# A change to a kernel

A Trainium2 kernel in Tile for eight cores. Each change is traced through the code before it is run; then its result is given, and at the end why.

## The inputs

From the reference program:

~~~python
D_MODEL = 2048
BATCH = 1
SEQ = 256
DEPTH = 1
GLA_HEADS = 4
GLA_KW = D_MODEL // 2
GLA_VW = D_MODEL
GLA_DK = GLA_KW // GLA_HEADS
GLA_DV = GLA_VW // GLA_HEADS
GATE_RANK = 16
GATE_NORM = 16.0
CHUNK = 64
CONV_W = D_MODEL
CONV_K = 3
FFN_HIDDEN = 4 * D_MODEL
EPS = 1e-6
_WIDTHS = (GLA_KW, GLA_KW, GLA_VW, GLA_VW, GATE_RANK, CONV_W, CONV_W, CONV_W, D_MODEL, D_MODEL)
IN_COLS = GLA_KW * 2 + GLA_VW * 2 + GATE_RANK + CONV_W * 3 + D_MODEL * 2
HEAD_DIM = 64
MIX_WIDTH = D_MODEL
N_HEADS_A = (MIX_WIDTH // 2) // HEAD_DIM
N_HEADS_B = (MIX_WIDTH // 2) // HEAD_DIM
WIDTH_A = N_HEADS_A * HEAD_DIM
WIDTH_B = N_HEADS_B * HEAD_DIM
IN_WIDTH = 4 * WIDTH_A + 4 * WIDTH_B
DILATED_CONFIGS = ((128, 1), (512, 4), (2048, 16))
NUM_BUCKETS = 32
T5_MAX_DISTANCE = 1024
GRID_W = 64
NA_ROWS = 8
NA_COLS = 16
NA_COL_BLOCKS = GRID_W // NA_COLS
NA_KEY_COLS = 2 * NA_COLS
DEEPNORM_ALPHA = (2.0 * DEPTH) ** 0.25
DEEPNORM_BETA = (8.0 * DEPTH) ** -0.25
LN_EPS = 1e-5
def setup_float32(seed=0):
    out = dict(first_inputs(seed))
    for name, value in second_inputs(seed + 1).items():
        if name != "x":
            out[name + "_2"] = value
    return out
def setup_float32(seed=0):
    import zlib
    import numpy as np
    out = dict(_drawn_inputs(seed))
    spreads = {}
    factors = {'b_gate': 8.0,
     'g_gla_norm': 8.0,
     'g_ffn': 3.442,
     'g_final': 2.777,
     't5_bias_2': 8.0,
     'na_rpb_2': 5.137,
     'ln_bias_2': 2.84}
    for name, (base, spread) in spreads.items():
        noise = np.random.default_rng([zlib.crc32(name.encode()), seed]).standard_normal(out[name].shape)
        drawn = base * np.exp(spread * noise) if base else spread * noise
        out[name] = jnp.asarray(drawn.astype(out[name].dtype))
    for name, factor in factors.items():
        out[name] = (out[name] * factor).astype(out[name].dtype)
    return out
def setup_inputs():
    return {k: jnp.asarray(v).astype(jnp.bfloat16) for k, v in setup_float32(0).items()}
~~~

## The kernel

This version passes the check below. Parts that the changes do not touch are left out, as marked.

~~~python
from contextlib import ExitStack
import numpy as np
import ml_dtypes
from concourse import mybir
import concourse.bass as bass
BF = mybir.dt.bfloat16
F32 = mybir.dt.float32
U8 = mybir.dt.uint8
U16 = mybir.dt.uint16
AF = mybir.ActivationFunctionType
OP = mybir.AluOpType
AX = mybir.AxisListType
ALL = ("core_a", "core_b", "hbm")
PAIR = ("core_a", "core_b")
GROUPS = [list(range(8))]
EPS = 1e-6
LN_EPS = 1e-5
# ... lines 18 to 24 stand in the diff
        "b_gate": (None, PAIR),
        "g_gla_norm": (None, "hbm"),
        "w_gla_out": (None, None, ALL),
        "conv_w": (None, None, ALL),
        "w_conv_out": (None, None, ALL),
        "w_o": (None, None, ALL),
        "g_ffn": (None, ALL),
        "w_ffn_up": (None, None, ALL),
        "w_ffn_down": (None, ALL, None),
        "g_final": (ALL,),
# ... lines 35 to 40 stand in the diff
    large = 8 + (np.log(np.maximum(n, 1) / 8) / np.log(1024 / 8) * 8).astype(np.int64)
    large = np.minimum(large, 15)
    return (rel > 0).astype(np.int64) * 16 + np.where(n < 8, n, large)
def _tables():
    d = np.arange(512) - 255
    onehot = np.zeros((32, 512), np.float32)
    onehot[_t5_buckets(d), np.arange(512)] = 1.0
    onehot[:, 511] = 0.0
# ... lines 49 to 54 left out
    st = np.clip(qc - 8, 0, 48)
# ... lines 56 to 58 left out
    sel = np.zeros((2, 128, 2), np.float32)
# ... lines 60 to 62 left out
def kernel(tc, ins, outs):
# ... lines 64 to 66 left out
    c_onehot = nc.inline_tensor(onehot_np.astype(bf16), name="c_onehot")
    c_mask = nc.inline_tensor(mask_np, name="c_mask")
    c_sel = nc.inline_tensor(sel_np, name="c_sel")
    c_ident = nc.inline_tensor(np.eye(128, dtype=np.float32).astype(bf16), name="c_ident")
    causal = (np.arange(128)[:, None] <= np.arange(128)[None, :])
    c_causal = nc.inline_tensor(causal.astype(np.uint8), name="c_causal")
    pair_np = np.zeros((8, 8, 128), np.float32)
# ... lines 74 to 80 stand in the diff
    p4 = pid % 4
    x = ins["x"]
# ... lines 83 to 88 stand in the diff
        ep = ctx.enter_context(tc.sbuf_pool(name="ep", bufs=1))
        dp = ctx.enter_context(tc.tile_pool(name="dp", bufs=1, space=bass.MemoryType.DRAM))
        pp = ctx.enter_context(tc.psum_pool(name="pp", bufs=1))
        def psum(tag="mm", bufs=3, dt=F32, w=512):
            return pp.tile([128, w], dt, name=tag, tag=tag, bufs=bufs)
        psum_tr = lambda: psum("tr", 2, BF, 1024)
        psum_g = lambda: psum("gla", 2)
        psum_s = lambda: psum("st", 1)
        def ev(nm, shape, dt=BF):
            return ep.tile(shape, dt, name=nm)
        bufs = [ep.tile([128, 4096], BF, name=f"rx{i}") for i in range(4)]
        class Rx:
            def __init__(self, buf, lo, n, shape):
                self.flat = buf[:, lo:lo + n]
                self.v = self.flat.rearrange("p (r c) -> p r c", r=8)
                self.v4 = None if shape is None else self.flat.rearrange("p (r e t) -> p r e t", r=8, e=2)
                self.k3 = None if shape is None else self.flat.rearrange("p (k t) -> p k t", k=16)
        half = lambda i, h: Rx(bufs[i], h * 2048, 2048, True)
        cev, oev = Rx(bufs[0], 0, 4096, True), Rx(bufs[1], 0, 4096, True)
        mev = [half(2, h) for h in range(2)]
# ... lines 109 to 121 stand in the diff
            sm = sem_of[id(dst)]
            inc = cc.remote_dma_broadcast_einops(dst_ap, src_ap, remote_sem=sm, **kw)
            cc.wait_inc(sm, inc, acquire=[dst.flat if isinstance(dst, Rx) else dst[:]])
        def gather(dst, src_ap):
            exchange(dst, dst.v if isinstance(dst, Rx) else dst[:], src_ap, repeat="R p f -> S p R f")
        def gather_row(dst, src_ap):
            exchange(dst, dst[:], src_ap, repeat="R p f -> S (R p) f")
        flat = lambda t: t[:].rearrange("p a b -> p (a b)")
        ident = cp.tile([128, 128], BF, name="ident")
        nc.scalar.dma_start(out=ident[:], in_=c_ident[:])
        xt = ap.tile([128, 2, 2048], BF, name="xt", tag="A")
        for hh in range(2):
            for tb in range(2):
                nc.sync.dma_start(out=xt[:, tb, hh * 1024:(hh + 1) * 1024],
                                  in_=x[0, tb * 128:(tb + 1) * 128, hh * 1024:(hh + 1) * 1024])
        prow = cp.tile([32, 128], BF, name="prow")
        nc.vector.memset(prow[:], 0.0)
        rows = lambda a: a.rearrange("(k p) -> k p", p=128)
        nc.scalar.dma_start(out=prow[0:16, :], in_=rows(ins["g_mix"][0]))
        nc.scalar.dma_start(out=prow[16:18, :], in_=rows(ins["b_gate"][0]))
        nc.scalar.dma_start(out=prow[18:20, :], in_=rows(ins["g_gla_norm"][0]))
# ... lines 143 to 176 stand in the diff
        wga = wcols("wga", w_in, pid * 256 + 12304)
# ... lines 178 to 195 stand in the diff
        dn_v = kview(ins["w_ffn_down"][0])
        dnv = lambda t: t[:].rearrange("p (k a) b -> p k (a b)", k=2)
        wdn = [wload(f"wdn{j}", lambda i, j=j: dn_v[:, 2 * j + i, :], lambda t, i: dnv(t)[:, i, :]) for j in range(4)]
# ... lines 199 to 208 stand in the diff
        epst = cp.tile([128, 2], F32, name="epst")
        nc.gpsimd.memset(epst[:, 0:1], EPS)
        nc.gpsimd.memset(epst[:, 1:2], LN_EPS)
        ones = cp.tile([128, 128], F32, name="ones")
        nc.gpsimd.memset(ones[:], 1.0)
        onesc = cp.tile([128, 1], BF, name="onesc")
# ... lines 215 to 227 left out
        hT = ap.tile([128, 16, T], BF, name="hT", tag="H")
        for kk in range(4):
            tp = psum_tr()
# ... lines 231 to 235 left out
            for k4 in range(4):
                k = kk * 4 + k4
                src = tp[:, k4 * 256:k4 * 256 + 256]
# ... lines 239 to 243 left out
        rs0 = cp.tile([128, 2], F32, name="rs0")
# ... lines 245 to 250 left out
        for tb in range(2):
            nc.vector.tensor_scalar(dg[:, tb, :], ident[:], rs0[:, tb:tb + 1], None, OP.mult)
        rps = psum_s()
        nc.tensor.matmul(rps[:, 0:T], lhsT=ones[:], rhs=flat(dg), start=True, stop=True)
        rbx = ap.tile([128, 3, T], F32, name="rbx")
        nc.vector.tensor_copy(rbx[:, 0, :], rps[:, 0:T])
        nc.vector.tensor_scalar(rbx[:, 1, :], rps[:, 0:T], 1.0 / 16, None, OP.mult)
# ... lines 258 to 288 stand in the diff
        for j in range(2):
            b = par[:, 16 + j:17 + j]
            nc.scalar.activation(za[:, j, :], zps[:, j * T:(j + 1) * T], AF.Abs, bias=b)
            nc.vector.tensor_scalar(zm[:, j, :], zps[:, j * T:(j + 1) * T], b, 0.0, OP.add, OP.min)
        nc.scalar.activation(flat(za), flat(za), AF.Exp, scale=-1.0)
        nc.scalar.activation(flat(za), flat(za), AF.Ln, bias=1.0)
        nc.vector.tensor_sub(zm[:], zm[:], za[:])
        for j in range(2):
# ... lines 297 to 303 stand in the diff
            nb = T // (2 * m)
            cv, dv = blocks(cum[:], m), blocks(dif[:, l], m)
            ref = cv[:, :, m - 1:m].to_broadcast([128, 2 * nb, m])
            nc.vector.tensor_sub(dv[:, :, 0:m], ref, cv[:, :, 0:m])
            nc.vector.tensor_sub(dv[:, :, m:2 * m], cv[:, :, m:2 * m], ref)
        cv, dv = blocks(cum[:], 16), blocks(dif[:, 3], 16)
        nc.vector.tensor_sub(dv, cv, cv[:, :, 15:16].to_broadcast([128, 16, 32]))
# ... lines 311 to 315 left out
        kT = ap.tile([128, 2, T], F32, name="kT", tag="kT")
        ps = psum()
        proj_f(wk, ps)
        nc.vector.tensor_mul(kT[:], v3(ps), rb2d(0))
        qT = ap.tile([128, 2, T], F32, name="qT", tag="qT")
        ps = psum()
# ... lines 322 to 327 left out
        nc.vector.tensor_mul(X[:, 3], fac[:, 3], qT[:])
        nc.vector.tensor_mul(X[:, 4], fac[:, 4], kT[:])
        ps = psum()
        proj_f(wr, ps)
        rt = ap.tile([128, 2, T], F32, name="rt", tag="z1")
        nc.vector.tensor_mul(rt[:], v3(ps), rb2d(0))
        rg = ap.tile([128, 2, T], F32, name="rg", tag="z2")
# ... lines 335 to 341 stand in the diff
            nc.tensor.matmul(sps[:, 256:384], lhsT=X[:, 0, j, 0:128], rhs=X[:, 0, j, 128:256], start=j == 0, stop=j == 1)
        nc.vector.tensor_copy(ST[:, 0, 128:256], sps[:, 256:384])
        sps = psum_g()
        for b in range(2):
            o = b * 128
            nc.tensor.matmul(sps[:, o:o + 128], lhsT=zero[:, 0:128], rhs=zero[:, 0:128], start=True, stop=False, skip_group_check=True)
            for j in range(2):
                nc.tensor.matmul(sps[0:64, o + 64:o + 128], lhsT=X[:, 1, j, o:o + 64], rhs=X[:, 1, j, o + 64:o + 128],
                                 start=False, stop=False, skip_group_check=True)
                for i in range(2):
                    s0 = 64 * i
                    nc.tensor.matmul(sps[s0:s0 + 32, o + s0 + 32:o + s0 + 64], lhsT=X[:, 2, j, o + s0:o + s0 + 32],
                                     rhs=X[:, 2, j, o + s0 + 32:o + s0 + 64], start=False, stop=False, skip_group_check=True,
                                     tile_position=(0, s0))
                for i in range(4):
                    s0 = 32 * i
                    nc.tensor.matmul(sps[s0:s0 + 32, o + s0:o + s0 + 32], lhsT=X[:, 4, j, o + s0:o + s0 + 32],
                                     rhs=X[:, 3, j, o + s0:o + s0 + 32], start=False, stop=(j == 1 and i == 3), skip_group_check=True,
# ... lines 360 to 370 stand in the diff
            sp = psum_s()
            for e in range(2):
                nc.tensor.matmul(sp[0:1, 0:n], lhsT=onesc[:], rhs=sq[:, e, :], start=e == 0, stop=e == 1)
            row = ep.tile([1, n], F32, name=nm)
            nc.scalar.copy(row[:], sp[0:1, 0:n])
            return row
        def rstd_bcast(rev, lhs, n, width, nm, expo=-0.5):
            sp = psum_s()
            nc.tensor.matmul(sp[:, 0:width], lhsT=lhs, rhs=rev[:], start=True, stop=True)
            out = ap.tile([128, width], F32, name=nm)
# ... lines 381 to 392 stand in the diff
        proj_f(wcx, ps)
        nc.vector.tensor_mul(pc[:, :, 2:T + 2], v3(ps), ccs[:])
        u = ap.tile([128, 2, T], F32, name="u", tag="z3")
        for e in range(2):
            w = lambda j: par[:, 24 + 2 * j + e:25 + 2 * j + e]
            nc.vector.tensor_scalar(u[:, e, :], pc[:, e, 0:T], w(0), None, OP.mult)
# ... lines 399 to 415 stand in the diff
            nc.vector.tensor_mul(sg[:], v3(ps), rb2d(0))
            sigmoid(flat(sg), flat(sg))
        xoT = ap.tile([128, 2, T], F32, name="xoT")
        xog = ap.tile([128, 2, T], F32, name="xog")
        tp = psum_tr()
        for e in range(2):
            for tb in range(2):
                nc.tensor.transpose(tp[:, e * 256 + tb * 128:e * 256 + tb * 128 + 128],
                                    xo[:, tb, e * 128:(e + 1) * 128], ident[:])
        nc.scalar.copy(flat(xoT), tp[:, 0:512])
        for e in range(2):
            nc.scalar.activation(xog[:, e, :], xoT[:, e, :], AF.Copy, scale=par[:, 20 + e:21 + e])
        vec = cp.tile([4, 512], BF, name="vec")
        bps = psum_g()
# ... lines 430 to 449 stand in the diff
            ps = psum()
            pv = ps[:].rearrange("p (a e t) -> p a e t", a=2, e=2)
            for a, (wt, src) in enumerate(((wco, cev), (wgo, oev))):
                for e in range(2):
                    for k in range(16):
                        nc.tensor.matmul(pv[:, a, e, :], lhsT=wt[:, k, e * 128:(e + 1) * 128], rhs=k3(src)[:, k, hs],
                                         start=k == 0, stop=k == 15)
            mb = ap.tile([128, 2, 128], F32, name="mb", tag="mb", bufs=2)
            ma = ap.tile([128, 2, 128], F32, name="ma", tag="ma", bufs=2)
            msend = ep.tile([128, 2, 128], BF, name=f"msend{h}")
            nc.vector.tensor_mul(mb[:], pv[:, 0], sgb[:, :, hs])
            for e in range(2):
# ... lines 462 to 478 stand in the diff
            nc.scalar.activation(x1q[:, :, hs], x1[:, :, hs], AF.Square)
        x1row = stat_row(x1q, T, "x1row")
        gather_row(x1row_ev, x1row[:])
        for e in range(2):
            nc.scalar.activation(x1g[:, e, :], x1[:, e, :], AF.Copy, scale=par[:, 22 + e:23 + e])
        hid_all = ap.tile([128, 2, 8, 128], BF, name="hid_all", tag="X")
        hid = [hid_all[:, h] for h in range(2)]
        for h in range(2):
            for m in range(4):
# ... lines 488 to 514 stand in the diff
            hs = slice(h * 128, h * 128 + 128)
            ps = psum_g()
            for r in range(8):
                nc.tensor.matmul(ps[:, 0:T], lhsT=ident[:], rhs=fev[h].v[:, r], start=r == 0, stop=r == 7)
            for e in range(2):
                nc.vector.scalar_tensor_tensor(x2s[h][:, e, :], ps[:, e * 128:(e + 1) * 128], par[:, 22 + e:23 + e], x1g[:, e, hs], OP.mult, OP.add)
# ... lines 521 to 543 stand in the diff
            rb_h[h] = rstd_bcast(x2row_ev[h], ones[0:8, :], 2048, 128, f"rb{h}")
            sp = psum_s()
            nc.tensor.matmul(sp[:, 0:1], lhsT=x2row_ev[h][:], rhs=ones[0:8, 0:1], start=True, stop=True)
            nc.scalar.activation(rbt[:, h:h + 1], sp[:, 0:1], AF.Ln, scale=1.0 / 2048, bias=epst[:, 0:1])
            nc.scalar.activation(rbt[:, h:h + 1], rbt[:, h:h + 1], AF.Exp, scale=-0.5)
        def proj2_v(h):
            ps = psum()
            for k in range(16):
                nc.tensor.matmul(ps[:, 0:T], lhsT=k3(x2ev[h])[:, k, :], rhs=w2vv[:, k, :], start=k == 0, stop=k == 15)
            nc.scalar.activation(v2[:, h, :], ps[:, 0:T], AF.Copy, scale=rbt[:, h:h + 1])
        def gate2(h):
# ... lines 555 to 655 stand in the diff
~~~

## The check

Each version is built for the chip and then run in the instruction-level simulator with its race detector on. The run must end, and the outputs must be finite and agree with the reference within bounds. A version can fail by a data race, a semaphore race, a deadlock, NaN or inf, wrong values, a read of memory that it has not written, or a refusal by the build. The simulator fills memory that was never written with NaN and refuses most reads of bytes that still belong to an earlier tile. Tile gives a tile its slot at its first write; tiles of one tag take their slots in the order in which the code first writes them, while other ready work may be reordered; a deadlock over slots is found when the kernel is built.

## Change 1, to the kernel above

~~~diff
--- before.py
+++ after.py
@@ -18,7 +18,7 @@
 ALPHA = 2.0 ** 0.25
 NEG = -1e30
 T = 256
-NW = 6
+NW = 9
 def input_shard_spec():
     return {
         "w_gate_up": (None, None, PAIR),
@@ -35,6 +35,8 @@
         "w_out_2": (None, None, ALL),
         "t5_bias_2": (None, ("core_b", "hbm")),
         "na_rpb_2": (None, ("core_b", "hbm"), None, None),
+        "ln_gain_2": (None, ALL),
+        "ln_bias_2": (None, ALL),
     }
 def _t5_buckets(rel):
     n = np.abs(rel)
@@ -74,7 +76,7 @@
     for c in range(8):
         pair_np[c, (c // 2) * 2:(c // 2) * 2 + 2, :] = 1.0
     c_pair = nc.inline_tensor(pair_np, name="c_pair")
-    c_rowsel = nc.inline_tensor(np.repeat(np.eye(4, dtype=np.float32), 128, axis=1).astype(bf16), name="c_rowsel")
+    c_anti = nc.inline_tensor(np.eye(128, dtype=np.float32)[::-1].astype(bf16), name="c_anti")
     pid = nc.sync.partition_id()
     head = pid // 2
     blk = pid // 4
@@ -83,6 +85,7 @@
     w_in = ins["w_in"][0].rearrange("(k p) n -> p k n", p=128)
     kview = lambda a: a.rearrange("(k p) n -> p k n", p=128)
     with ExitStack() as ctx:
+        ctx.enter_context(tc.manual_schedule(engines={mybir.EngineType.PE, mybir.EngineType.SP, mybir.EngineType.Pool}))
         wp = ctx.enter_context(tc.sbuf_pool(name="wp", bufs=1))
         cp = ctx.enter_context(tc.sbuf_pool(name="cp", bufs=1))
         ap = ctx.enter_context(tc.sbuf_pool(name="ap", bufs=1))
@@ -109,13 +112,14 @@
         x1ev = [half(3, h) for h in range(2)]
         fev = [half(0, h) for h in range(2)]
         x2ev = [half(1, h) for h in range(2)]
-        yev = [Rx(bufs[2], e * 2048, 2048, None) for e in range(2)]
-        zev = [ev(f"zev{h}", [128, 8, T + 4], U16) for h in range(2)]
+        yev = [half(2, h) for h in range(2)]
+        zev = [half(3, h) for h in range(2)]
+        zst_ev = [ev(f"zst_ev{h}", [128, 8, 2], F32) for h in range(2)]
         orow_ev = ev("orow_ev", [8, T], F32)
         x1row_ev = ev("x1row_ev", [8, T], F32)
         x2row_ev = [ev(f"x2row_ev{h}", [8, 128], F32) for h in range(2)]
-        others = [*zev, orow_ev, x1row_ev, *x2row_ev]
-        every = [cev, oev, *mev, *x1ev, *fev, *x2ev, *yev, *others]
+        others = [*zst_ev, orow_ev, x1row_ev, *x2row_ev]
+        every = [cev, oev, *mev, *x1ev, *fev, *x2ev, *yev, *zev, *others]
         cc = ctx.enter_context(tc.collective(replica_groups=GROUPS, shared_outs=[t[:] for t in bufs + others], sems=len(every)))
         sem_of = {id(t): sm for t, sm in zip(every, cc.sems)}
         def exchange(dst, dst_ap, src_ap, **kw):
@@ -143,34 +147,44 @@
         nc.scalar.dma_start(out=prow[20:22, :], in_=rows(ins["g_ffn"][0]))
         nc.scalar.dma_start(out=prow[22:24, :], in_=rows(ins["g_final"]))
         nc.scalar.dma_start(out=prow[24:30, :], in_=ins["conv_w"][0].rearrange("j (k p) -> (j k) p", p=128))
+        loads, marks = {}, {}
         def wload(nm, src, dst=None):
             t = wp.tile([128, 16, T], BF, name=nm, tag="w", bufs=NW)
-            for i in range(2):
-                if dst is None:
-                    nc.sync.dma_start(out=t[:, 8 * i:8 * i + 8, :], in_=src(i))
-                else:
-                    nc.sync.dma_start(out=dst(t, i), in_=src(i))
+            loads[nm] = [nc.sync.dma_start(out=t[:, 8 * i:8 * i + 8, :] if dst is None else dst(t, i), in_=src(i)) for i in range(2)]
             return t
+        def load_after(nm, part, ins):
+            tc.add_manual_dep(loads[nm][part].ins, ins.ins.name,
+                              mybir.DependencyInfo(mybir.DependencyClass.Sync, mybir.DependencyReason.DATA), reason="load pacing")
         def wcols(nm, view, off):
             return wload(nm, lambda i: view[:, 8 * i:8 * i + 8, bass.ds(off, T)])
         def wfull(nm, view):
             return wload(nm, lambda i: view[:, 8 * i:8 * i + 8, :])
-        wv = wcols("wv", w_in, pid * 256 + 2048)
         wlr = cp.tile([128, 16, 16], BF, name="wlr")
         nc.sync.dma_start(out=wlr[:], in_=w_in[:, :, 6144:6160])
+        wv = wcols("wv", w_in, pid * 256 + 2048)
         wgu = cp.tile([16, T], BF, name="wgu")
         nc.scalar.dma_start(out=wgu[:], in_=ins["w_gate_up"][0])
         causm = cp.tile([128, 128], U8, name="causm")
         nc.scalar.dma_start(out=causm[:], in_=c_causal[:])
+        onehot = cp.tile([32, 512], BF, name="onehot")
+        nc.scalar.dma_start(out=onehot[:], in_=c_onehot[:])
+        t5 = cp.tile([32, 4], BF, name="t5")
+        nc.scalar.dma_start(out=t5[:], in_=ins["t5_bias_2"][:, :])
+        vb = cp.tile([4, 512], BF, name="vb")
+        nc.vector.memset(vb[:], 0.0)
+        nc.scalar.dma_start(out=vb[:, 48:496].rearrange("h (j c) -> h j c", c=64)[:, :, 0:31], in_=ins["na_rpb_2"][0, :, 4:11, :])
+        anti = cp.tile([128, 128], BF, name="anti")
+        nc.scalar.dma_start(out=anti[:], in_=c_anti[:])
         wk = wcols("wk", w_in, head * 256 + 1024)
         wq = wcols("wq", w_in, head * 256)
-        xo = ap.tile([128, 2, T], BF, name="xo")
-        for tb in range(2):
-            nc.sync.dma_start(out=xo[:, tb, :], in_=x[0, tb * 128:(tb + 1) * 128, bass.ds(pid * 256, T)])
+        wr = wcols("wr", w_in, pid * 256 + 4096)
         sel = cp.tile([128, 2], F32, name="sel")
+        nc.sync.dma_start(out=sel[:], in_=c_sel[bass.ds(blk, 1), :, :].rearrange("o p c -> (o p) c"))
         pairsel = cp.tile([8, 128], F32, name="pairsel")
         nc.sync.dma_start(out=pairsel[:], in_=c_pair[bass.ds(pid, 1), :, :].rearrange("o p c -> (o p) c"))
-        wr = wcols("wr", w_in, pid * 256 + 4096)
+        xo = ap.tile([128, 2, T], BF, name="xo", tag="xo")
+        for tb in range(2):
+            nc.sync.dma_start(out=xo[:, tb, :], in_=x[0, tb * 128:(tb + 1) * 128, bass.ds(pid * 256, T)])
         wcc = wcols("wcc", w_in, pid * 256 + 8208)
         wcx = wcols("wcx", w_in, pid * 256 + 10256)
         wcb = wcols("wcb", w_in, pid * 256 + 6160)
@@ -178,18 +192,6 @@
         wgb = wcols("wgb", w_in, pid * 256 + 14352)
         wco = wfull("wco", kview(ins["w_conv_out"][0]))
         wgo = wfull("wgo", kview(ins["w_gla_out"][0]))
-        nc.sync.dma_start(out=sel[:], in_=c_sel[bass.ds(blk, 1), :, :].rearrange("o p c -> (o p) c"))
-        onehot = cp.tile([32, 512], BF, name="onehot")
-        nc.sync.dma_start(out=onehot[:], in_=c_onehot[:])
-        t5 = cp.tile([32, 4], BF, name="t5")
-        nc.sync.dma_start(out=t5[:], in_=ins["t5_bias_2"][:, :])
-        vb = cp.tile([4, 512], BF, name="vb")
-        nc.vector.memset(vb[:], 0.0)
-        nc.sync.dma_start(out=vb[:, 48:496].rearrange("h (j c) -> h j c", c=64)[:, :, 0:31], in_=ins["na_rpb_2"][0, :, 4:11, :])
-        rowsel = cp.tile([4, 512], BF, name="rowsel")
-        nc.sync.dma_start(out=rowsel[:], in_=c_rowsel[:])
-        maskt = cp.tile([128, 2, T], F32, name="maskt")
-        nc.sync.dma_start(out=maskt[:], in_=c_mask[bass.ds(blk, 1), :, :, :].rearrange("o p t c -> (o p) t c"))
         wo = wfull("wo", kview(ins["w_o"][0]))
         up_v = kview(ins["w_ffn_up"][0])
         wup = [wfull(f"wup{i}", up_v[:, :, i * 256:(i + 1) * 256]) for i in range(4)]
@@ -199,10 +201,12 @@
         w2v = kview(ins["w_in_2"][0])
         w2 = [wcols(f"w2{i}", w2v, blk * 4096 + p4 * 256 + i * 1024) for i in (1, 0, 2, 3)]
         w2k, w2q, w2vv, w2g = w2
+        maskt = cp.tile([128, 2, T], F32, name="maskt")
+        nc.sync.dma_start(out=maskt[:], in_=c_mask[bass.ds(blk, 1), :, :, :].rearrange("o p t c -> (o p) t c"))
         wout = wfull("wout", kview(ins["w_out_2"][0]))
-        lnp = wp.tile([128, 2, 2048], BF, name="lnp", tag="w", bufs=NW)
-        nc.sync.dma_start(out=lnp[:, 0, :], in_=ins["ln_gain_2"][0:1, :].to_broadcast([128, 2048]))
-        nc.sync.dma_start(out=lnp[:, 1, :], in_=ins["ln_bias_2"][0:1, :].to_broadcast([128, 2048]))
+        lnp = cp.tile([128, 2, T], BF, name="lnp")
+        nc.sync.dma_start(out=lnp[:, 0, :], in_=ins["ln_gain_2"][0:1, :].to_broadcast([128, T]))
+        nc.sync.dma_start(out=lnp[:, 1, :], in_=ins["ln_bias_2"][0:1, :].to_broadcast([128, T]))
         nc.scalar.preload_act_table_set("natural_log_exp_and_others")
         zero = cp.tile([128, 256], BF, name="zero")
         nc.vector.memset(zero[:], 0.0)
@@ -258,31 +262,34 @@
         nc.vector.tensor_mul(rbx[:, 2, :], rbx[:, 0, :], rbx[:, 0, :])
         rb2d = lambda i, n=2: rbx[:, i, :].unsqueeze(1).to_broadcast([128, n, T])
         v3 = lambda ps, n=2: ps[:].rearrange("p (j t) -> p j t", j=n)
-        def proj_f(wt, ps):
-            for e in range(2):
+        def proj_f(wt, ps, es=(0, 1)):
+            for e in es:
                 for k in range(16):
                     nc.tensor.matmul(ps[:, e * T:(e + 1) * T], lhsT=wt[:, k, e * 128:(e + 1) * 128], rhs=hT[:, k, :],
                                      start=k == 0, stop=k == 15)
         vt = ap.tile([128, 2, T], BF, name="vt", tag="vt")
         lrt = ap.tile([128, 2, 16], BF, name="lrt")
-        for tb in range(2):
-            ps = psum()
-            for k in range(16):
-                nc.tensor.matmul(ps[:, 0:T], lhsT=hT[:, k, tb * 128:(tb + 1) * 128], rhs=wv[:, k, :], start=k == 0, stop=k == 15)
-            nc.scalar.activation(vt[:, tb, :], ps[:, 0:T], AF.Copy, scale=rs0[:, tb:tb + 1])
-        ps = psum()
+        ps = psum_g()
         for tb in range(2):
             for k in range(16):
                 nc.tensor.matmul(ps[:, tb * 16:tb * 16 + 16], lhsT=hT[:, k, tb * 128:(tb + 1) * 128], rhs=wlr[:, k, :], start=k == 0, stop=k == 15)
             nc.scalar.activation(lrt[:, tb, :], ps[:, tb * 16:tb * 16 + 16], AF.Copy, scale=rs0[:, tb:tb + 1])
-        tp = psum_tr()
-        lrT = ap.tile([16, T], BF, name="lrT")
-        for tb in range(2):
-            nc.tensor.transpose(tp[0:16, tb * 128:(tb + 1) * 128], lrt[:, tb, :], ident[:])
-        nc.vector.tensor_copy(lrT[:], tp[0:16, 0:T])
+        vps = [psum(), psum()]
+        for kh in range(2):
+            for tb in range(2):
+                for k in range(8 * kh, 8 * kh + 8):
+                    nc.tensor.matmul(vps[tb][:, 0:T], lhsT=hT[:, k, tb * 128:(tb + 1) * 128], rhs=wv[:, k, :], start=k == 0, stop=k == 15)
+            if kh == 0:
+                tp = psum_tr()
+                lrT = ap.tile([16, T], BF, name="lrT")
+                for tb in range(2):
+                    nc.tensor.transpose(tp[0:16, tb * 128:(tb + 1) * 128], lrt[:, tb, :], ident[:])
+                nc.vector.tensor_copy(lrT[:], tp[0:16, 0:T])
         zps = psum_g()
         for j in range(2):
             nc.tensor.matmul(zps[:, j * T:(j + 1) * T], lhsT=wgu[:, j * 128:(j + 1) * 128], rhs=lrT[:], start=True, stop=True)
+        for tb in range(2):
+            nc.scalar.activation(vt[:, tb, :], vps[tb][:, 0:T], AF.Copy, scale=rs0[:, tb:tb + 1])
         za = ap.tile([128, 2, T], F32, name="za", tag="z1")
         zm = ap.tile([128, 2, T], F32, name="zm", tag="z2")
         cum = ap.tile([128, 2, T], F32, name="cum", tag="z3")
@@ -297,7 +304,7 @@
             nc.vector.tensor_tensor_scan(cum[:, j, :], ones[:, 0:1].to_broadcast([128, T]), zm[:, j, :], 0.0, OP.mult, OP.add)
         LV = (128, 64, 32)
         dif = ap.tile([128, 5, 2, T], F32, name="dif", tag="C")
-        fac = ap.tile([128, 5, 2, T], F32, name="fac", tag="F")
+        fac = dif
         X = ap.tile([128, 5, 2, T], BF, name="X", tag="X")
         blocks = lambda t, m: t.rearrange("p j (n s) -> p (j n) s", s=2 * m)
         for l, m in enumerate(LV):
@@ -335,7 +342,7 @@
         sigmoid(flat(rg), flat(rt))
         for e in range(2):
             nc.vector.scalar_tensor_tensor(rg[:, e, :], rg[:, e, :], par[:, 18 + e:19 + e], rt[:, e, :], OP.mult, OP.mult)
-        ST = ap.tile([128, 2, T], BF, name="ST")
+        ST = ap.tile([128, 2, T], BF, name="ST", tag="ST")
         nc.gpsimd.memset(ST[:], 0.0)
         sps = psum_g()
         for j in range(2):
@@ -360,11 +367,13 @@
                                      tile_position=(0, s0))
         for b in range(2):
             nc.vector.copy_predicated(ST[:, b, b * 128:b * 128 + 128], causm[:], sps[:, b * 128:b * 128 + 128])
+        ccps = psum()
+        proj_f(wcc, ccps, (0,))
         ops = psum_g()
         for e in range(2):
             nc.tensor.matmul(ops[:, e * T:(e + 1) * T], lhsT=vt[:, 0, e * 128:(e + 1) * 128], rhs=ST[:, 0, :], start=True, stop=False, skip_group_check=True)
             nc.tensor.matmul(ops[:, e * T + 128:(e + 1) * T], lhsT=vt[:, 1, e * 128:(e + 1) * 128], rhs=ST[:, 1, 128:256], start=False, stop=True, skip_group_check=True)
-        osq = ap.tile([128, 2, T], BF, name="osq")
+        osq = ap.tile([128, 2, T], BF, name="osq", tag="osq")
         nc.scalar.activation(flat(osq), ops[:], AF.Square)
         nc.vector.tensor_mul(flat(rg), ops[:], flat(rg))
         def stat_row(sq, n, nm):
@@ -381,12 +390,11 @@
             nc.scalar.activation(out[:], sp[:, 0:width], AF.Ln, scale=1.0 / n, bias=epst[:, 0:1])
             nc.scalar.activation(out[:], out[:], AF.Exp, scale=expo)
             return out
+        proj_f(wcc, ccps, (1,))
+        ccs = ap.tile([128, 2, T], F32, name="ccs", tag="z1")
+        nc.vector.tensor_mul(ccs[:], v3(ccps), rb2d(2))
         orow = stat_row(osq, T, "orow")
         gather_row(orow_ev, orow[:])
-        ps = psum()
-        proj_f(wcc, ps)
-        ccs = ap.tile([128, 2, T], F32, name="ccs", tag="z1")
-        nc.vector.tensor_mul(ccs[:], v3(ps), rb2d(2))
         pc = ap.tile([128, 2, T + 2], F32, name="pc")
         nc.gpsimd.memset(pc[:], 0.0)
         ps = psum()
@@ -399,17 +407,18 @@
             nc.vector.scalar_tensor_tensor(u[:, e, :], pc[:, e, 1:T + 1], w(1), u[:, e, :], OP.mult, OP.add)
             nc.vector.scalar_tensor_tensor(u[:, e, :], pc[:, e, 2:T + 2], w(2), u[:, e, :], OP.mult, OP.add)
         nc.vector.tensor_mul(u[:], u[:], rb2d(0))
+        csend = ep.tile([128, 2, T], BF, name="csend")
+        ps = psum()
+        proj_f(wcb, ps, (0,))
         orb = rstd_bcast(orow_ev, pairsel[:], 512, T, "orb")
         osend = ep.tile([128, 2, T], BF, name="osend")
         nc.vector.tensor_mul(osend[:], rg[:], orb[:].unsqueeze(1).to_broadcast([128, 2, T]))
         gather(oev, flat(osend))
-        csend = ep.tile([128, 2, T], BF, name="csend")
-        ps = psum()
-        proj_f(wcb, ps)
+        proj_f(wcb, ps, (1,))
         nc.vector.tensor_mul(flat(csend), ps[:], flat(u))
         gather(cev, flat(csend))
-        sga = ap.tile([128, 2, T], F32, name="sga")
-        sgb = ap.tile([128, 2, T], F32, name="sgb")
+        sga = ap.tile([128, 2, T], F32, name="sga", tag="sga")
+        sgb = ap.tile([128, 2, T], F32, name="sgb", tag="sgb")
         for wt, sg in ((wga, sga), (wgb, sgb)):
             ps = psum()
             proj_f(wt, ps)
@@ -430,20 +439,12 @@
         nc.tensor.matmul(bps[0:4, :], lhsT=t5[:], rhs=onehot[:], start=True, stop=True)
         nc.vector.tensor_scalar(vb[:], vb[:], sel[0:4, 1:2], None, OP.mult)
         nc.vector.scalar_tensor_tensor(vec[:], bps[0:4, :], sel[0:4, 0:1], vb[:], OP.mult, OP.add)
-        dvec = dp.tile([4, 128, 512], BF, name="dvec")
-        vrep = ap.tile([128, 4, 512], BF, name="vrep", tag="X")
-        for h in range(4):
-            bps = psum_g()
-            nc.tensor.matmul(bps[:], lhsT=rowsel[:, h * 128:(h + 1) * 128], rhs=vec[:], start=True, stop=True)
-            nc.scalar.copy(vrep[:, h, :], bps[:])
-        nc.scalar.dma_start(out=dvec[:].rearrange("h p i -> p h i"), in_=vrep[:])
-        toep = ap.tile([128, 2, 4, T], BF, name="toep", tag="F")
+        dvec = dp.tile([4, 512], BF, name="dvec")
+        nc.scalar.dma_start(out=dvec[:], in_=vec[:])
+        toep = ap.tile([128, 2, 4, T], BF, name="toep")
         for tb in range(2):
             base = dvec[:]
-            nc.scalar.dma_start(out=toep[:, tb], in_=bass.AP(tensor=base.tensor, offset=base.offset + 255 - tb * 128, ap=[[511, 128], [128 * 512, 4], [1, T]]))
-        bias = ap.tile([128, 2, 4, T], F32, name="bias", tag="C")
-        for tb in range(2):
-            nc.gpsimd.tensor_tensor(bias[:, tb], toep[:, tb], maskt[:, tb, :].unsqueeze(1).to_broadcast([128, 4, T]), OP.add)
+            nc.scalar.dma_start(out=toep[:, tb], in_=bass.AP(tensor=base.tensor, offset=base.offset + 128 - tb * 128, ap=[[1, 128], [512, 4], [1, T]]))
         k3 = lambda t: t.k3
         for h in range(2):
             hs = slice(h * 128, h * 128 + 128)
@@ -462,17 +463,18 @@
                 nc.vector.tensor_mul(ma[:, e, :], pv[:, 1, e, :], sga[:, e, hs])
                 nc.vector.tensor_add(msend[:, e, :], ma[:, e, :], mb[:, e, :])
             gather(mev[h], flat(msend))
-        x1 = ap.tile([128, 2, T], F32, name="x1")
-        x1g = ap.tile([128, 2, T], F32, name="x1g")
-        x1q = ap.tile([128, 2, T], BF, name="x1q")
+        x1 = ap.tile([128, 2, T], F32, name="x1", tag="z1")
+        x1g = ap.tile([128, 2, T], F32, name="x1g", tag="qT")
+        x1q = ap.tile([128, 2, T], BF, name="x1q", tag="ST")
         for h in range(2):
             hs = slice(h * 128, h * 128 + 128)
             ps = psum()
             x1s = ep.tile([128, 2, 128], BF, name=f"x1s{h}")
             for e in range(2):
                 for k in range(16):
-                    nc.tensor.matmul(ps[:, e * 128:(e + 1) * 128], lhsT=wo[:, k, e * 128:(e + 1) * 128], rhs=k3(mev[h])[:, k, :],
-                                     start=k == 0, stop=k == 15)
+                    mm = nc.tensor.matmul(ps[:, e * 128:(e + 1) * 128], lhsT=wo[:, k, e * 128:(e + 1) * 128], rhs=k3(mev[h])[:, k, :],
+                                          start=k == 0, stop=k == 15)
+                    marks.setdefault(f"wo{h}", mm)
                 nc.vector.scalar_tensor_tensor(x1s[:, e, :], ps[:, e * 128:(e + 1) * 128], par[:, 20 + e:21 + e], xog[:, e, hs], OP.mult, OP.add)
             gather(x1ev[h], flat(x1s))
             nc.vector.tensor_add(x1[:, :, hs], v3(ps, 4)[:, 0:2, :], xoT[:, :, hs])
@@ -488,27 +490,31 @@
                 ps = psum()
                 for e in range(2):
                     for k in range(16):
-                        nc.tensor.matmul(ps[:, e * 128:(e + 1) * 128], lhsT=wup[m][:, k, e * 128:(e + 1) * 128], rhs=k3(x1ev[h])[:, k, :],
-                                         start=k == 0, stop=k == 15)
+                        mm = nc.tensor.matmul(ps[:, e * 128:(e + 1) * 128], lhsT=wup[m][:, k, e * 128:(e + 1) * 128], rhs=k3(x1ev[h])[:, k, :],
+                                              start=k == 0, stop=k == 15)
+                        marks.setdefault(f"up{h}{m}", mm)
                 rl = ap.tile([128, T], F32, name="rl", tag="rl", bufs=2)
                 nc.scalar.activation(rl[:], ps[:, 0:T], AF.Relu)
                 nc.vector.tensor_mul(hid[h][:, 2 * m:2 * m + 2, :].rearrange("p a b -> p (a b)"), rl[:], rl[:])
             if h == 0:
                 rb2 = rstd_bcast(x1row_ev, ones[0:8, :], 2048, T, "rb2", -1.0)
-        x2 = ap.tile([128, 2, T], F32, name="x2")
+        load_after("wup3", 0, marks["wo0"])
+        load_after("wup3", 1, marks["wo1"])
+        load_after("wdn0", 0, marks["up00"])
+        x2 = ap.tile([128, 2, T], F32, name="x2", tag="kT")
         x2q = [ap.tile([128, 2, 128], BF, name=f"x2q{h}") for h in range(2)]
         x2s = [ep.tile([128, 2, 128], BF, name=f"x2s{h}") for h in range(2)]
         fs_all = ap.tile([128, 2, 16, 128], BF, name="fs_all", tag="H")
-        for h in range(2):
+        def down(h, c4):
             hs = slice(h * 128, h * 128 + 128)
-            for c4 in range(4):
-                ps = psum()
-                for c in range(4):
-                    cc_ = c4 * 4 + c
-                    for k in range(8):
-                        nc.tensor.matmul(ps[:, c * 128:(c + 1) * 128], lhsT=dnv(wdn[k // 2])[:, k % 2, cc_ * 128:(cc_ + 1) * 128],
-                                         rhs=hid[h][:, k, :], start=k == 0, stop=k == 7)
-                nc.vector.tensor_mul(fs_all[:, h, c4 * 4:c4 * 4 + 4, :], v3(ps, 4), rb2[:, hs].unsqueeze(1).to_broadcast([128, 4, 128]))
+            ps = psum()
+            for c in range(4):
+                cc_ = c4 * 4 + c
+                for k in range(8):
+                    nc.tensor.matmul(ps[:, c * 128:(c + 1) * 128], lhsT=dnv(wdn[k // 2])[:, k % 2, cc_ * 128:(cc_ + 1) * 128],
+                                     rhs=hid[h][:, k, :], start=k == 0, stop=k == 7)
+            nc.vector.tensor_mul(fs_all[:, h, c4 * 4:c4 * 4 + 4, :], v3(ps, 4), rb2[:, hs].unsqueeze(1).to_broadcast([128, 4, 128]))
+        def send_down(h):
             exchange(fev[h], fev[h].v, fs_all[:, h].rearrange("p (s e) t -> p s (e t)", e=2),
                      rearrange="R p S f -> S p R f")
         def reduce_x2(h):
@@ -521,23 +527,26 @@
             gather(x2ev[h], flat(x2s[h]))
             nc.vector.tensor_add(x2[:, :, hs], v3(ps, 4)[:, 0:2, :], x1[:, :, hs])
             nc.scalar.activation(x2q[h][:], x2[:, :, hs], AF.Square)
+        def x2_stat(h):
             row = stat_row(x2q[h], 128, f"x2row{h}")
             gather_row(x2row_ev[h], row[:])
-        k2 = ap.tile([128, 2, T], BF, name="k2")
-        q2 = ap.tile([128, 2, T], BF, name="q2")
-        v2 = ap.tile([128, 2, T], BF, name="v2")
-        g2 = ap.tile([128, 2, T], F32, name="g2")
-        sg2 = ap.tile([128, 2, T], F32, name="sg2")
-        uo = ap.tile([128, 2, T], F32, name="uo")
+        k2 = ap.tile([128, 2, T], BF, name="k2", tag="vt")
+        q2 = ap.tile([128, 2, T], BF, name="q2", tag="xo")
+        v2 = ap.tile([128, 2, T], BF, name="v2", tag="osq")
+        g2 = ap.tile([128, 2, T], F32, name="g2", tag="z2")
+        sg2 = ap.tile([128, 2, T], F32, name="sg2", tag="sgb")
+        uo = ap.tile([128, 2, T], F32, name="uo", tag="sga")
         rbt = ap.tile([128, 2], F32, name="rbt")
         rba = ap.tile([128, 2], F32, name="rba")
         rb_h = [None, None]
-        def proj2_f(wt, h, dst, sc):
+        def proj2_f(wt, h, dst, sc, st=None):
             ps = psum()
             for e in range(2):
                 for k in range(16):
                     nc.tensor.matmul(ps[:, e * 128:(e + 1) * 128], lhsT=wt[:, k, e * 128:(e + 1) * 128], rhs=k3(x2ev[h])[:, k, :],
                                      start=k == 0, stop=k == 15)
+            if st is not None:
+                stats2(st)
             hs = slice(h * 128, h * 128 + 128)
             nc.vector.scalar_tensor_tensor(dst[:, :, hs], v3(ps, 4)[:, 0:2, :], sc, rb_h[h][:].unsqueeze(1).to_broadcast([128, 2, 128]), OP.mult, OP.mult)
         def stats2(h):
@@ -555,101 +564,106 @@
             hs = slice(h * 128, h * 128 + 128)
             proj2_f(w2g, h, g2, 1.0)
             sigmoid(sg2[:, :, hs], g2[:, :, hs])
-            nc.gpsimd.tensor_mul(sg2[:, :, hs], sg2[:, :, hs], g2[:, :, hs])
+            nc.vector.tensor_mul(sg2[:, :, hs], sg2[:, :, hs], g2[:, :, hs])
         def residual(h):
             tp = psum_tr()
             for e in range(2):
                 nc.tensor.transpose(tp[:, e * 128:e * 128 + 128], x2s[h][:, e, :], ident[:])
             nc.vector.tensor_scalar(uo[:, h, :], tp[:, 0:256], rbt[:, h:h + 1], ALPHA, OP.mult, OP.mult)
+        for c4 in range(4):
+            down(0, c4)
+        send_down(0)
+        down(1, 0)
+        down(1, 1)
         reduce_x2(0)
-        stats2(0)
-        proj2_f(w2k, 0, k2, 1.0)
+        down(1, 2)
+        x2_stat(0)
+        down(1, 3)
+        send_down(1)
+        proj2_f(w2k, 0, k2, 1.0, 0)
         proj2_f(w2q, 0, q2, 0.125)
+        reduce_x2(1)
         proj2_v(0)
-        reduce_x2(1)
+        x2_stat(1)
         gate2(0)
         residual(0)
-        stats2(1)
-        proj2_f(w2k, 1, k2, 1.0)
+        proj2_f(w2k, 1, k2, 1.0, 1)
+        S = ap.tile([128, 2, 4, T], F32, name="S", tag="A")
+        mx = ap.tile([128, 2, 4], F32, name="mx")
+        sm = ap.tile([128, 2, 4], F32, name="sm")
+        Pm = ap.tile([128, 2, 4, T], BF, name="Pm", tag="C")
+        PT = ap.tile([128, 2, 4, T], BF, name="PT", tag="X")
+        ysend = [ep.tile([128, 2, 128], BF, name=f"ysend{tb}") for tb in range(2)]
+        def scores(tb):
+            for pr in range(2):
+                ps = psum_g()
+                for i in range(2):
+                    hd = pr * 2 + i
+                    b0 = i * 64
+                    o = ps[:, i * T:(i + 1) * T]
+                    nc.tensor.matmul(o, lhsT=anti[:], rhs=toep[:, tb, hd, :], start=True, stop=False)
+                    nc.tensor.matmul(o, lhsT=q2[b0:b0 + 64, pr, tb * 128:(tb + 1) * 128], rhs=k2[b0:b0 + 64, pr, :], start=False, stop=True)
+                for i in range(2):
+                    hd = pr * 2 + i
+                    nc.vector.tensor_tensor_reduce(S[:, tb, hd, :], ps[:, i * T:(i + 1) * T], maskt[:, tb, :], -1.0, 3e38,
+                                                   OP.add, OP.min, mx[:, tb, hd:hd + 1])
+                    nc.scalar.activation(Pm[:, tb, hd, :], S[:, tb, hd, :], AF.Exp, scale=-1.0, bias=mx[:, tb, hd:hd + 1],
+                                         accum_out=sm[:, tb, hd:hd + 1])
+            nc.vector.reciprocal(sm[:, tb, :], sm[:, tb, :])
+            for hd in range(4):
+                nc.vector.tensor_scalar(Pm[:, tb, hd, :], Pm[:, tb, hd, :], sm[:, tb, hd:hd + 1], None, OP.mult)
+        def attend(tb):
+            tp = psum_tr()
+            for hd in range(4):
+                for kb in range(2):
+                    nc.tensor.transpose(tp[:, hd * 256 + kb * 128:hd * 256 + kb * 128 + 128], Pm[:, tb, hd, kb * 128:(kb + 1) * 128], ident[:])
+            pt = PT[:, tb].rearrange("p h c -> p (h c)")
+            nc.scalar.copy(pt[:, 0:512], tp[:, 0:512])
+            nc.vector.tensor_copy(pt[:, 512:1024], tp[:, 512:1024])
+            ps = psum()
+            for hd in range(4):
+                r0 = (hd % 2) * 64
+                e = hd // 2
+                for kb in range(2):
+                    nc.tensor.matmul(ps[r0:r0 + 64, e * 128:(e + 1) * 128], lhsT=v2[:, kb, hd * 64:(hd + 1) * 64], rhs=PT[:, tb, hd, kb * 128:(kb + 1) * 128],
+                                     start=kb == 0, stop=kb == 1, tile_position=(0, r0), skip_group_check=True)
+            nc.vector.tensor_mul(ysend[tb][:], v3(ps, 4)[:, 0:2, :], sg2[:, :, tb * 128:(tb + 1) * 128])
+            gather(yev[tb], flat(ysend[tb]))
+        scores(0)
         proj2_f(w2q, 1, q2, 0.125)
-        S = ap.tile([128, 4, 2, T], F32, name="S", tag="A")
-        mx = ap.tile([128, 4, 2], F32, name="mx")
-        sm = ap.tile([128, 4, 2], F32, name="sm")
-        Pm = ap.tile([128, 4, 2, T], BF, name="Pm", tag="F")
-        PT = ap.tile([128, 4, 2, T], BF, name="PT", tag="X")
-        for hd in range(4):
-            b0 = (hd % 2) * 64
-            ps = psum_g()
-            for tb in range(2):
-                nc.tensor.matmul(ps[:, tb * T:(tb + 1) * T], lhsT=q2[b0:b0 + 64, hd // 2, tb * 128:(tb + 1) * 128],
-                                 rhs=k2[b0:b0 + 64, hd // 2, :], start=True, stop=True)
-            for tb in range(2):
-                nc.vector.tensor_tensor_reduce(S[:, hd, tb, :], ps[:, tb * T:(tb + 1) * T], bias[:, tb, hd, :], -1.0, 3e38,
-                                               OP.add, OP.min, mx[:, hd, tb:tb + 1])
-                nc.scalar.activation(Pm[:, hd, tb, :], S[:, hd, tb, :], AF.Exp, scale=-1.0, bias=mx[:, hd, tb:tb + 1],
-                                     accum_out=sm[:, hd, tb:tb + 1])
-            nc.vector.reciprocal(sm[:, hd, :], sm[:, hd, :])
-            for tb in range(2):
-                nc.vector.tensor_scalar(Pm[:, hd, tb, :], Pm[:, hd, tb, :], sm[:, hd, tb:tb + 1], None, OP.mult)
+        scores(1)
         proj2_v(1)
+        attend(0)
         gate2(1)
         residual(1)
-        ysend = [ep.tile([128, T], BF, name=f"ysend{e}") for e in range(2)]
-        for e in range(2):
-            for hd in (2 * e, 2 * e + 1):
-                tp = psum_tr()
-                for kb in range(2):
-                    for tb in range(2):
-                        nc.tensor.transpose(tp[:, kb * 256 + tb * 128:kb * 256 + tb * 128 + 128],
-                                            Pm[:, hd, tb, kb * 128:(kb + 1) * 128], ident[:])
-                nc.scalar.copy(PT[:, hd].rearrange("p k t -> p (k t)"), tp[:, 0:512])
-            ps = psum()
-            for hh in range(2):
-                hd = 2 * e + hh
-                for kb in range(2):
-                    nc.tensor.matmul(ps[hh * 64:hh * 64 + 64, 0:T], lhsT=v2[:, kb, hd * 64:(hd + 1) * 64], rhs=PT[:, hd, kb, :],
-                                     start=kb == 0, stop=kb == 1, tile_position=(0, hh * 64), skip_group_check=True)
-            nc.vector.tensor_mul(ysend[e][:], ps[:, 0:T], sg2[:, e, :])
-            gather(yev[e], ysend[e][:])
-        zps2 = [psum("mm", 3), psum("mm", 3)]
-        woutv = wout[:].rearrange("p (r e) c -> p r e c", e=2)
-        for e in range(2):
-            for tb in range(2):
-                for r in range(8):
-                    nc.tensor.matmul(zps2[tb][:, 0:T], lhsT=yev[e].v[:, r, tb * 128:(tb + 1) * 128], rhs=woutv[:, r, e, :],
-                                     start=e == 0 and r == 0, stop=e == 1 and r == 7)
-        zstat = ap.tile([128, 2, 2], F32, name="zstat")
+        attend(1)
         zf = ap.tile([128, 2, T], F32, name="zf", tag="z1")
         zj = ap.tile([128, 2, T], F32, name="zj", tag="z2")
-        zs = [ep.tile([128, T + 4], U16, name=f"zs{tb}") for tb in range(2)]
-        for tb in range(2):
-            nc.vector.scalar_tensor_tensor(zf[:, tb, :], zps2[tb][:, 0:T], 1.0, uo[:, tb, :], OP.mult, OP.add, accum_out=zstat[:, tb, 0:1])
-            nc.vector.tensor_copy(zs[tb][:, 0:T].bitcast(BF), zf[:, tb, :])
-            nc.scalar.activation(zj[:, tb, :], zf[:, tb, :], AF.Square, accum_out=zstat[:, tb, 1:2])
-            nc.vector.tensor_copy(zs[tb][:, T:T + 4].bitcast(F32), zstat[:, tb, :])
-            gather(zev[tb], zs[tb][:])
-        lng, lnb = lnp[:, 0, :], lnp[:, 1, :]
+        zn = ap.tile([128, 2, T], F32, name="zn", tag="kT")
+        zstat = [ep.tile([128, 2], F32, name=f"zstat{tb}") for tb in range(2)]
+        zs = [ep.tile([128, T], BF, name=f"zs{tb}") for tb in range(2)]
         zsum = ap.tile([128, 2, 2], F32, name="zsum")
-        mean = ap.tile([128, 2], F32, name="mean")
         var = ap.tile([128, 2], F32, name="var")
         nmr = ap.tile([128, 2], F32, name="nmr")
-        ot = ap.tile([128, 2, 2048], BF, name="ot", tag="H")
-        oz = ap.tile([128, 2, 2048], BF, name="oz", tag="A")
-        for tb in range(2):
-            stv = zev[tb][:, :, T:T + 4].bitcast(F32).rearrange("p r s -> p s r")
-            nc.vector.reduce_sum(zsum[:, tb, :], stv, axis=AX.X)
-            m, v, n = mean[:, tb:tb + 1], var[:, tb:tb + 1], nmr[:, tb:tb + 1]
-            nc.vector.tensor_scalar(m, zsum[:, tb, 0:1], 1.0 / 2048, None, OP.mult)
-            nc.vector.tensor_mul(v, m, m)
-            nc.vector.scalar_tensor_tensor(v, zsum[:, tb, 1:2], 1.0 / 2048, v, OP.mult, OP.subtract)
-            nc.vector.tensor_scalar(v, v, 0.0, None, OP.max)
+        for tb in range(2):
+            ps = psum()
+            for k in range(16):
+                nc.tensor.matmul(ps[:, 0:T], lhsT=k3(yev[tb])[:, k, :], rhs=wout[:, k, :], start=k == 0, stop=k == 15)
+            nc.vector.scalar_tensor_tensor(zf[:, tb, :], ps[:, 0:T], 1.0, uo[:, tb, :], OP.mult, OP.add, accum_out=zstat[tb][:, 0:1])
+            nc.scalar.activation(zj[:, tb, :], zf[:, tb, :], AF.Square, accum_out=zstat[tb][:, 1:2])
+            gather(zst_ev[tb], zstat[tb][:])
+        for tb in range(2):
+            nc.vector.reduce_sum(zsum[:, tb, :], zst_ev[tb][:].rearrange("p r s -> p s r"), axis=AX.X)
+            v, n = var[:, tb:tb + 1], nmr[:, tb:tb + 1]
+            nc.vector.tensor_scalar(zsum[:, tb, :], zsum[:, tb, :], 1.0 / 2048, None, OP.mult)
+            m = zsum[:, tb, 0:1]
+            nc.vector.scalar_tensor_tensor(n, m, -1.0, m, OP.mult, OP.mult)
+            nc.vector.tensor_scalar(v, zsum[:, tb, 1:2], n, 0.0, OP.add, OP.max)
             nc.scalar.activation(v, v, AF.Ln, bias=epst[:, 1:2])
             nc.scalar.activation(v, v, AF.Exp, scale=-0.5)
-            nc.vector.scalar_tensor_tensor(n, m, -1.0, v, OP.mult, OP.mult)
-            for hh in range(2):
-                cs = slice(hh * 1024, hh * 1024 + 1024)
-                z3 = zev[tb][:, hh * 4:hh * 4 + 4, 0:T].bitcast(BF)
-                nc.scalar.activation(oz[:, tb, cs].rearrange("p (r c) -> p r c", r=4), z3, AF.Identity, scale=v, bias=n)
-                nc.vector.tensor_mul(ot[:, tb, cs], oz[:, tb, cs], lng[:, cs])
-                nc.vector.tensor_add(ot[:, tb, cs], ot[:, tb, cs], lnb[:, cs])
-                nc.sync.dma_start(out=outs[0][0, tb * 128:(tb + 1) * 128, cs], in_=ot[:, tb, cs])
+            nc.vector.tensor_scalar(zn[:, tb, :], zf[:, tb, :], m, v, OP.subtract, OP.mult)
+            nc.vector.tensor_mul(zn[:, tb, :], zn[:, tb, :], lnp[:, 0, :])
+            nc.vector.tensor_add(zs[tb][:], zn[:, tb, :], lnp[:, 1, :])
+            gather(zev[tb], zs[tb][:])
+        for tb in range(2):
+            (nc.sync, nc.scalar)[tb].dma_start(out=outs[0][0, tb * 128:(tb + 1) * 128, :], in_=zev[tb].flat)
~~~

### Trace

1. Hunks in order.
 - NW 6→9 (tag "w").
 - ln_gain_2/ln_bias_2 sharded over ALL.
 - c_rowsel becomes c_anti.
 - manual_schedule for PE, SP and Pool.
 - yev become `half(2, h)` of the same bufs[2], zev halves of bufs[3], with new zst_ev.
 - Loads are reordered and load_after added.
 - lnp is [128,2,T] in cp.
 - The wv products split by k halves.
 - fac = dif.
 - wcc and wcb projections split by e.
 - The Toeplitz path uses a [4,512] dvec and anti.
 - Many ap tiles share tags (z1, z2, kT, qT, ST, vt, xo, osq, sga, sgb).
 - down, send and reduce interleave.
 - Softmax runs per tb; LayerNorm runs on own columns.

2. Space. One w tile is 16·256·2 = 8 KiB, so three more cost 24 KiB. Removed: zev, 2·8·260·2 ≈ 8.1 KiB; tag F, 10 KiB; and x1, x1g, x1q, x2, k2, q2, v2, g2, sg2, uo, 2+2+1+2+1+1+1+2+2+2 = 16 KiB. Added: toep 4 KiB, lnp 1 KiB, anti 0.25 KiB; rowsel returns 1 KiB. The net is about −6 KiB, so space shrinks.

3. Do the weight slots cycle with SP in program order? The indices are wv0 wk1 wq2 wr3 wcc4 wcx5 wcb6 wga7 wgb8 | wco9 wgo10 wo11 wup12–15 wdn16–19 w2k20 w2q21 w2vv22 w2g23 wout24. Tile n waits for the release of n−9: wco for wv, wup3 for wcb, wdn3 for wgo, w2k for wo, wout for wup3. Each release is by matmuls that need only smaller indices. w2g(23) needs wup2, read before any `down`. maskt sits behind w2g and is first read in scores(0), which does not release w2g or anything before it. No cycle.

4. load_after: wup3 part 0 waits for the first wo matmul of h=0, part 1 for that of h=1, wdn0 for up00. wo0 needs wo (11) and mev[0], hence 9 and 10, all ahead of 15 on SP. up00 needs wup0 (12) and x1ev[0], ahead of 16. On PE, up00 precedes the first read of wup3 (m=3). Closed.

5. PE order against PSUM: mm 3 + tr 2 + gla 2 + st 1 = 8 banks. vps hold two mm banks, and lrt's ps and zps are gla. ccps stays open across ops (gla) and closes before `ps = psum()` for wcx. The wcb tile is held across orb's st bank. proj2_f holds one mm while stats2 takes st twice in turn. Nothing needs a fourth mm bank to release one.

6. Accumulation bits. vps[0] and vps[1] are separate banks, each `start=k == 0` once. ccps e=1 starts after e=0 has finished; start clears bits, not data, as the Trainium skill's PSUM page states. In scores, each o gets an anti start, then a q2·k2 add, before the next i starts: closed per half. The row tiles 0–63 and 64–127 share the bank; could they collide? Between them stands the anti matmul of i=1 with K=128, needing every row group, so the two partial tiles are not adjacent. attend's heads 0 and 2 share quadrants 0–1 in different columns, one finished before the other; heads 1 and 3 likewise.

7. Toeplitz values. toep[p',h,c] = dvec[h, 128−128·tb+p'+c]. anti sends p' = 127−p, so row p holds index 255−128·tb−p+c. The old source offset 255−128·tb+511p+c in rows of 512 is index 255−128·tb−p+c: equal. The largest index, tb=0, is 128+127+255 = 510; the smallest, tb=1, is 0. In range. The mask is added by DVE from maskt, its first input in PSUM and the second in SBUF, so only one PSUM tensor.

8. fac = dif. Lines 311 to 315, which fill fac from dif, are left out. If a factor 4 were taken from dif[:,3] after factor 3 had overwritten it, values would break. dif has five entries while the printed lines fill 0 to 3, which is compatible with dif[:,4] being written before one exponential over all. This is not decidable from the printed lines and no fault follows.

9. Tag order. z1: za, rt, ccs, x1, zf; x1 is last read in reduce_x2(1), zf is written after attend(1). kT: kT, x2, zn. qT: qT, x1g. vt→k2, osq→v2, xo→q2, sga→uo, sgb→sg2: the old readers end at the merge or earlier. z2: zm→rg→g2→zj, g2 last read in gate2(1). X: X, hid_all, PT; hid is read by the last down before attend. C: dif→Pm. H: hT→fs_all, hT last read by wgb. First writes follow code order throughout.

10. Can a peer's write hit a half still being read? yev[0] overlays mev[0]. A peer sends it after k2's h=1 half, so after every core's x2ev[1]; each core's x2s[1] reads x1g of h=1, behind its wo matmuls on mev[0] and mev[1]. zev overlays x1ev, whose readers fed hid, then fev, which every core received before x2. fev over cev: fs_all multiplies rb2, which needs x1row from all cores, hence both halves of every core's merge. x2ev over oev follows from that too. `every` includes zev and zst_ev, so each has its own semaphore.

11. Names and order in the tail. `stats2(st)` sets rb_h before `rb_h[h]` is read. scores(0) needs k2's both halves and q2's h=0: `proj2_f(w2k, 1, k2, 1.0, 1)` precedes. attend(0) needs v2's both halves: `proj2_v(1)` precedes. reduce_x2(0) follows send_down(0), and reduce_x2(1) follows send_down(1). rowsel, vrep and bias have no remaining printed reader.

12. attend copies tp's halves on ACT and DVE, one bank. The skill's PSUM page makes simultaneous reads a collision, but both are of one tile and Tile orders two engines on a bank within a tensor.

13. Layouts. yev: k = 2r+e, channel r·256+e·128+p, matching kview rows of wout. PT block kb is keys × queries, and v2[:,kb] is keys × 64. LayerNorm: n = −m², v = max(E+n, 0), zn = (z−m)·rstd; lnp is this core's 256 columns, as w_out_2's are. zev.flat holds r·256+c, the output column. Pointer scalars m and v are both fp32.

14. Pool order. The bias add and the sg2 product left Pool. If the exchanges and their waits stand there, their sequence orow, oev, cev, mev, x1ev, x1row, fev0, x2ev0, x2row0, fev1, x2ev1, x2row1, y, zst, zev follows the data on every core alike.

15. Weighing. No certain fault appears. The unseen exponential lines behind `fac = dif` are the main doubt, then the manual pacing edges. The riskiest new access is the remote write of zev over x1ev, closed by the chain from hid through `send_down` and the gathered zst_ev. The forecast is a pass.

Verdict before the run: it passes the check (chance of passing: 78 in 100).

### Result

The version failed with a data race.

~~~text
concourse.bass_interp.WorkerRaceCondition: Worker process crashed during simulation: 1 (exit code 1), 2 (exit code 1), 3 (exit code 1), 4 (exit code 1), 5 (exit code 1), 6 (exit code 1), 7 (exit code 1), 8 (exit code 1)
Worker 1 raised bass_rust.PsumBankConflict: PSUM bank conflict (core 0): PE WRITE(gla_1903) and the earlier PE WRITE(gla_1903) both use PSUM bank 1, partitions 0-31, and nothing orders them: the earlier instruction is PE instruction #2583 and engine PE is only synchronized with PE instructions through #2578. PSUM collision: two Tensor Engine matmuls from different row tiles (stationary operands at SBUF partitions 0 and 64, tiling mode 64x128) write the same PSUM bank quadrant (partitions 0-127 and 0-127) without ordering. The PE array runs different row tiles of one tiling mode concurrently; o [cut]
Prior Instruction I-1905 :  PE Matmult wait:S[DVE_88]>=113 out=[dt.float32@gla_1903_set:[[512, 128], [1, 256]]] in=[dt.bfloat16@k2_1387_set:[[512, 64], [1, 256]], dt.bfloat16@q2_1388_set:[[512, 64], [1, 128]]] start_tensor_calc=False stop_tensor_calc=True tile_size=(64, 128) tile_position=(0, 0) ldweights=False  layer=timed_kernel
Current Instruction I-1907 :  PE Matmult out=[dt.float32@gla_1903_set+256:[[512, 128], [1, 256]]] in=[dt.bfloat16@k2_1387_set+32768:[[512, 64], [1, 256]], dt.bfloat16@q2_1388_set+32768:[[512, 64], [1, 128]]] start_tensor_calc=False stop_tensor_calc=True tile_size=(64, 128) tile_position=(64, 0) ldweights=False  update:S[PE_88]+=4 layer=timed_kernel
Prior Instruction Traceback:
File "kernel.py", line 632, in kernel
scores(0)
File "kernel.py", line 605, in scores
nc.tensor.matmul(o, lhsT=q2[b0:b0 + 64, pr, tb * 128:(tb + 1) * 128], rhs=k2[b0:b0 + 64, pr, :], start=False, stop=True)
~~~

## Trying a fix

The message names two PE matmuls of `scores(0)`, both into `gla_1903`, bank 1: the earlier, #2583 (I-1905), has its stationary operand at partition 0; the current one, I-1907, has it at partition 64. Both run in mode 64x128, and PE is synchronized only through #2578. The end of the sentence is cut. The change's loop gives one `psum_g()` tile to a pair `pr`; `b0 = i * 64` then puts heads 2·pr and 2·pr+1, two row tiles, into its halves. Disjoint columns do not help, and the `anti` matmul between them does not count as ordering in this check, so step 6 dismissed the hazard wrongly. A repair must keep each bank to one row tile. Pairing heads 0, 2 and heads 1, 3 does so without another bank. Both `pr` iterations and both `scores` calls share the slip; no other printed site was found.

~~~diff
--- before.py
+++ after.py
@@ -596,15 +596,15 @@
         ysend = [ep.tile([128, 2, 128], BF, name=f"ysend{tb}") for tb in range(2)]
         def scores(tb):
-            for pr in range(2):
+            for i in range(2):
                 ps = psum_g()
-                for i in range(2):
+                b0 = i * 64
+                for pr in range(2):
                     hd = pr * 2 + i
-                    b0 = i * 64
-                    o = ps[:, i * T:(i + 1) * T]
+                    o = ps[:, pr * T:(pr + 1) * T]
                     nc.tensor.matmul(o, lhsT=anti[:], rhs=toep[:, tb, hd, :], start=True, stop=False)
                     nc.tensor.matmul(o, lhsT=q2[b0:b0 + 64, pr, tb * 128:(tb + 1) * 128], rhs=k2[b0:b0 + 64, pr, :], start=False, stop=True)
-                for i in range(2):
+                for pr in range(2):
                     hd = pr * 2 + i
-                    nc.vector.tensor_tensor_reduce(S[:, tb, hd, :], ps[:, i * T:(i + 1) * T], maskt[:, tb, :], -1.0, 3e38,
+                    nc.vector.tensor_tensor_reduce(S[:, tb, hd, :], ps[:, pr * T:(pr + 1) * T], maskt[:, tb, :], -1.0, 3e38,
                                                    OP.add, OP.min, mx[:, tb, hd:hd + 1])
                     nc.scalar.activation(Pm[:, tb, hd, :], S[:, tb, hd, :], AF.Exp, scale=-1.0, bias=mx[:, tb, hd:hd + 1],
~~~

Each `gla` tile now receives only `b0 = 0` or only `b0 = 64` products, plus full-height `anti` products, which the message did not object to. A reused slot waits for the DVE reads of its previous tile, and those follow its matmuls. Tile count, space and values stay the same, and each half closes before the next start. The remaining doubt is a later fault in `attend` or the tail exchanges that this early stop hid. Chance of passing: 85 in 100.

The patched version passed the check.

The run confirms that keeping each bank of `scores` to one row tile clears the conflict, and that no second fault stood behind it in this check; the patched version was not run on a chip. The patch cures the fault by layout and adds no wait. It gives up no part of the change: the tile count and the products are the same, and only the head order becomes 0, 2, 1, 3. Keeping each bank to one row tile was not the only possible repair, as the try has it: a real wait between the writes of the two row tiles would meet the rule too.

## Why change 1 failed

The deciding rule is in the message and on the Trainium skill's PSUM page: different row tiles of one tiling mode must not write one bank × quadrant at the same time, and software has to order them. The old kernel was protected by its layout: it took one `psum_g()` per `hd`, with both `tb` matmuls at the same `b0`.

For a chip the harm is unclear. The page's measurements give error 1004 or silently wrong sums for two row tiles; this sequence, with a 128-row matmul between, was not run on one.

The trace in hindsight. Step 6 is wrong. It raised the right question, "could they collide?", on the right lines, and closed it with "Between them stands the anti matmul of i=1 with K=128, needing every row group, so the two partial tiles are not adjacent."

That a matmul in between orders the writes was assumed. No printed line waits between the two q2·k2 matmuls, and queue order alone is not enough across row tiles.

The removed code showed the contrast: `b0` was constant within a tile, and the new loop varied it. That was visible before the run.

Step 15's "No certain fault appears" and its forecast of a pass fall with step 6, and its ranking put `fac = dif` first. The patched version keeps `fac = dif`, the manual pacing edges and the write of zev over x1ev, and it passes; so the doubts ranked highest were not the fault.

To carry over. When a change regroups small-K matmuls into shared PSUM tiles, list for each bank the start partitions of the stationary operands. Two different row tiles of one tiling mode that write the same quadrant of one bank need a real wait or an explicit drain between them, or separate tiles; a full-height matmul between them did not satisfy this checker.
